# A change to a kernel

A Trainium2 kernel in raw Bass. Each change is traced through the code before it is run; then its result is given, and at the end why.

## The inputs

From the reference program:

~~~python
D_MODEL = 1024
BATCH = 1
SEQ = 256
DEPTH = 1
DEC_BATCH = 1
DEC_SEQ = 2048
PAST_LEN = 128
N_ATTN_HEADS = 4
QK_DIM = 64
V_DIM = 2 * QK_DIM
ATTN_WIDTH = N_ATTN_HEADS * V_DIM
QK_WIDTH = N_ATTN_HEADS * 2 * QK_DIM
N_FOURIER_GROUPS = 4
FOURIER_GROUP_DIM = 128
FOURIER_WIDTH = N_FOURIER_GROUPS * FOURIER_GROUP_DIM
MIX_WIDTH = ATTN_WIDTH + FOURIER_WIDTH
IN_WIDTH = 2 * QK_WIDTH + ATTN_WIDTH + FOURIER_WIDTH
D_FF = -(-8 * D_MODEL // (3 * 256)) * 256
ROPE_THETA = 10000.0
Q_BLOCK = 128
LN_EPS = 1e-5
ALPHA = (2 * DEPTH) ** 0.25
BETA = (8 * DEPTH) ** -0.25
N_MOD = 6
kernel_name = 'hymba_fnet_diffattn_deepnorm_encoder'
_drawn_inputs = setup_inputs
def setup_inputs(seed: int = 0) -> dict:
    key = jax.random.key(seed)
    ks = jax.random.split(key, 24)
    nrm = lambda k, shape, s: jax.random.normal(k, shape, jnp.float32) * s
    w_in = nrm(ks[4], (DEPTH, D_MODEL, IN_WIDTH), D_MODEL ** -0.5)
    v_scale = jnp.concatenate([jnp.ones((2 * QK_WIDTH,), jnp.float32),
                               jnp.full((ATTN_WIDTH,), BETA, jnp.float32),
                               jnp.ones((FOURIER_WIDTH,), jnp.float32)])
    w_in = w_in * v_scale
    return {
        'x_prompt': nrm(ks[0], (BATCH, SEQ, D_MODEL), 1.0),
        'x_sample': nrm(ks[1], (DEC_BATCH, DEC_SEQ, D_MODEL), 1.0),
        'c_prompt': nrm(ks[2], (BATCH, D_MODEL), 1.0),
        'c_sample': nrm(ks[3], (DEC_BATCH, D_MODEL), 1.0),
        'w_ada': nrm(ks[5], (DEPTH, D_MODEL, N_MOD * D_MODEL), 0.1 * D_MODEL ** -0.5),
        'b_ada': nrm(ks[6], (DEPTH, N_MOD * D_MODEL), 0.01),
        'w_in': w_in,
        'lambda_q1': nrm(ks[7], (DEPTH, QK_DIM), 0.1),
        'lambda_k1': nrm(ks[8], (DEPTH, QK_DIM), 0.1),
        'lambda_q2': nrm(ks[9], (DEPTH, QK_DIM), 0.1),
        'lambda_k2': nrm(ks[10], (DEPTH, QK_DIM), 0.1),
        'subln_g': 1.0 + nrm(ks[11], (DEPTH, V_DIM), 0.02),
        'w_fourier': nrm(ks[12], (DEPTH, N_FOURIER_GROUPS, FOURIER_GROUP_DIM, FOURIER_GROUP_DIM), FOURIER_GROUP_DIM ** -0.5),
        'w_out': nrm(ks[13], (DEPTH, MIX_WIDTH, D_MODEL), BETA * MIX_WIDTH ** -0.5),
        'ln1_g': 1.0 + nrm(ks[14], (DEPTH, D_MODEL), 0.02),
        'ln1_b': nrm(ks[15], (DEPTH, D_MODEL), 0.02),
        'w_gate': nrm(ks[16], (DEPTH, D_MODEL, D_FF), BETA * D_MODEL ** -0.5),
        'w_up': nrm(ks[17], (DEPTH, D_MODEL, D_FF), BETA * D_MODEL ** -0.5),
        'w_down': nrm(ks[18], (DEPTH, D_FF, D_MODEL), BETA * D_FF ** -0.5),
        'ln2_g': 1.0 + nrm(ks[19], (DEPTH, D_MODEL), 0.02),
        'ln2_b': nrm(ks[20], (DEPTH, D_MODEL), 0.02),
    }
def setup_inputs(seed=0):
    import zlib
    import numpy as np
    out = dict(_drawn_inputs(seed))
    spreads = {}
    factors = {'lambda_q1': 31.712,
     'lambda_k1': 49.64,
     'lambda_q2': 24.467,
     'lambda_k2': 38.392,
     'subln_g': 61.69,
     'ln1_g': 23.651,
     'ln1_b': 23.459,
     'ln2_g': 23.545,
     'ln2_b': 24.214,
     'w_gate': 4.852,
     'w_up': 4.733,
     'w_down': 4.731}
    for name, (base, spread) in spreads.items():
        noise = np.random.default_rng([zlib.crc32(name.encode()), seed]).standard_normal(out[name].shape)
        drawn = base * np.exp(spread * noise) if base else spread * noise
        out[name] = __import__('jax').numpy.asarray(drawn.astype(out[name].dtype))
    for name, factor in factors.items():
        out[name] = (out[name] * factor).astype(out[name].dtype)
    return out
~~~

## The kernel

This version passes the check below. Parts that the changes do not touch are left out, as marked.

~~~python
from contextlib import ExitStack
import concourse.bass as bass
from concourse import mybir
F32 = mybir.dt.float32
F32R = mybir.dt.float32r
ALU = mybir.AluOpType
ACT = mybir.ActivationFunctionType
AX_X = mybir.AxisListType.X
P = 128
D = 1024
KD = D // P
PROMPT, SAMPLE = 256, 2048
PT, ST = PROMPT // P, SAMPLE // P
NT = PT + ST
HEADS, QK, MAPS = 4, 64, 2
GROUPS = 4
WIDTH = 2048
MOD = 6 * D
# ... lines 19 to 31 left out
    def sb(self, name, shape, dt=F32):
        return self.ctx.enter_context(self.nc.sbuf_tensor(f"{self.tag}_{name}", shape, dt))
    def ps(self, name, shape, dt=F32):
        return self.ctx.enter_context(self.nc.psum_tensor(f"{self.tag}_{name}", shape, dt))
    def sem(self, name):
        self.sems.append(self.nc.alloc_semaphore(f"{self.tag}_{name}"))
        return self.sems[-1]
# ... lines 39 to 49 left out
def over_tiles(eng, body, chains=(), per_tile=()):
    body(0, 0)
    body(1, 1)
    starts = [c.base + c.n for c in chains]
    with eng.Fori(0, (NT - 4) // 2) as j:
        for c, s, k in zip(chains, starts, per_tile):
            c.base, c.n = s + 2 * k * j, 0
        body(2 + 2 * j, 0)
        body(3 + 2 * j, 1)
        for c, k in zip(chains, per_tile):
            assert c.n == 2 * k, (c.n, k)
    for c, s, k in zip(chains, starts, per_tile):
        c.base, c.n = s + (NT - 4) * k, 0
    body(NT - 2, 0)
    body(NT - 1, 1)
def at(t, n):
    return not isinstance(t, int) or t >= n
def last(t):
    return isinstance(t, int) and t == NT - 1
def modulation(nc, keep, cT, w_ada, b_ada, mod_rows, lam_in):
    with ExitStack() as ctx:
        s = Scope(nc, ctx, "mod")
        RING, HALF, NCH = 4, MOD // 2, MOD // 2 // 512
# ... lines 73 to 76 left out
        rows = s.sb("rows", [2, MOD])
# ... lines 78 to 81 left out
        cols = s.ps("cols", [P, 32, 2])
        lamb = s.ps("lamb", [P, 512])
        in_landed, c_landed, silu_done = s.sem("in_landed"), s.sem("c_landed"), s.sem("silu_done")
# ... lines 85 to 87 left out
        lam_diff, lamb_done, stored = s.sem("lam_diff"), s.sem("lamb_done"), s.sem("stored")
# ... lines 89 to 132 left out
                m = nc.tensor.transpose(cols[:, n, :], rows[:, part:part + P], keep["ident"][0:2, 0:2])
# ... lines 134 to 167 left out
def project(nc, keep, x, w_in, rope, q_d, k_d, v_d, u_d):
    with ExitStack() as ctx:
# ... lines 170 to 179 left out
        turned = s.sb("turned", [P, 2, 2, 512])
        out = s.sb("out", [P, 1, WIDTH])
        stats = s.sb("stats", [P, 2, 2, 6])
# ... lines 183 to 188 stand in the diff
        w_hi_done, w_lo_done = s.sem("w_hi_done"), s.sem("w_lo_done")
# ... lines 190 to 193 left out
        turned_done, qk_out, vu_out = s.sem("turned_done"), s.sem("qk_out"), s.sem("vu_out")
        stored = s.sem("stored")
        block = ctx.enter_context(nc.Block())
        def by_head(dram, t):
            if isinstance(t, int) and t < PT:
                return dram[HEADS * ST:].rearrange("(h i) p d -> i p h d", i=PT)[t]
            return dram[:HEADS * ST].rearrange("(h i) p d -> i p h d", i=ST)[t - PT]
        @block.sync
        def _(sp):
# ... lines 203 to 214 left out
            for k in range(KD):
# ... lines 216 to 233 stand in the diff
                act.wait_ge(h_done, t + 1)
# ... lines 235 to 240 stand in the diff
                nc.scalar.activation(w_hi[:, k, :], w_raw[:, k % 2, :], ACT.Copy).then_inc(w_hi_done, 1)
            def body(t, slot):
# ... lines 243 to 253 stand in the diff
                pool.wait_ge(var_done, t + 1)
                nc.gpsimd.tensor_tensor(mv[:, slot, 3:4], mv[:, slot, 2:3], keep["minus_half"][:], ALU.pow).then_inc(rstd_done, 1)
            def split_l(t, slot):
# ... lines 257 to 259 left out
                nc.gpsimd.tensor_tensor(h_lo[:, slot, :, :], h_raw[:], h_hi[:, slot, :, :].bitcast(F32),
                                        ALU.subtract).then_inc(hlo_done, 1)
            rstd(0, 0)
            split_l(0, 0)
            def body(t, slot):
                if not last(t):
# ... lines 266 to 272 stand in the diff
                                            ALU.add).then_inc(qk_out, 1)
            over_tiles(pool, body)
        @block.tensor
        def _(pe):
# ... lines 277 to 281 left out
                    m = nc.tensor.transpose(tp[:, k, :], x_n[:, slot, k * P:(k + 1) * P], keep["ident"][:])
                m.then_inc(tp_done, 1)
            def products(c, k, slot):
                cols = slice(c * 512, (c + 1) * 512)
                nc.tensor.matmul(acc[:, c, :], h_hi[:, slot, k, :], w_hi[:, k, cols], start=(k == 0), stop=False)
# ... lines 287 to 292 stand in the diff
                    transposes(t + 1, 1 - slot)
                pe.wait_ge(hlo_done, t + 1)
                if isinstance(t, int) and t == 0:
                    for k in range(KD):
                        pe.wait_ge(w_lo_done, k + 1)
                        for c in range(4):
                            m = products(c, k, slot)
                            if k == KD - 1:
                                m.then_inc(chunk_done[c], 1)
                    return
                for c in range(4):
                    if c < 2:
                        pe.wait_ge(turned_done, 2 * t + c - 1)
                    else:
                        pe.wait_ge(vu_out, 2 * t + c - 3)
# ... lines 308 to 314 stand in the diff
            def norm(t, slot):
                dve.wait_ge(x_landed[slot], 16 * ((t - slot) // 2 + 1) if isinstance(t, int) else x_count(t, slot))
                if at(t, 2):
# ... lines 318 to 325 left out
                nc.vector.tensor_scalar(x_n[:, slot, :], x_in[:, slot, :], mv[:, slot, 0:1], mv[:, slot, 3:4],
                                        ALU.subtract, ALU.mult).then_inc(xn_done, 1)
# ... lines 328 to 345 left out
            def body(t, slot, loads):
                if not last(t):
                    counts[1 - slot] = 16 * loads
                    norm(t + 1, 1 - slot)
                    modulate(t + 1, 1 - slot)
                if at(t, 1):
                    dve.wait_ge(qk_out, 2 * t)
                half = QK // 2
                for c in (0, 1):
                    dve.wait_ge(chunk_done[c], t + 1)
                    if c == 0:
                        dve.wait_ge(rot_landed[slot], 16 * ((t - slot) // 2 + 1) if isinstance(t, int) else rot_value[slot])
                    src = acc[:, c, :].rearrange("p (m d) -> p m d", d=QK)
                    direct = turned[:, c, 0, :].rearrange("p (m d) -> p m d", d=QK)
                    cross = turned[:, c, 1, :].rearrange("p (m d) -> p m d", d=QK)
                    def table(which, a, b):
                        return rot[:, slot, which, a:b].unsqueeze(1).to_broadcast([P, 8, b - a])
                    nc.vector.tensor_tensor(direct, src, table(0, 0, QK), ALU.mult)
                    nc.vector.tensor_tensor(cross[:, :, 0:half], src[:, :, half:QK], table(1, 0, half), ALU.mult)
                    nc.vector.tensor_tensor(cross[:, :, half:QK], src[:, :, 0:half], table(1, half, QK),
                                            ALU.mult).then_inc(turned_done, 1)
# ... lines 367 to 379 left out
class Step:
    def __init__(self, quad, c, head, n=None):
        self.quad, self.c, self.head, self.n = quad, c, head, n
        self.N = 4 * quad + c
        self.half = 2 * quad + c // 2
        self.known = isinstance(self.N, int)
        self.odd = c % 2
    def at(self, least):
        return not self.known or self.N >= least
# ... lines 389 to 391 left out
def head_steps(eng, step):
# ... lines 393 to 404 left out
    for n in range(5):
        step(Step((total + n) // 4, n % 4, HEADS - 1, ST + n))
def attention_sample(nc, keep, q_d, k_d, v_d, att_d):
# ... lines 408 to 424 stand in the diff
        peak = s.sb("peak", [P, MAPS, 4])
        sums = s.sb("sums", [P, 2, 2, MAPS])
        total = s.sb("total", [P, 4, MAPS])
# ... lines 428 to 434 left out
        sc = s.ps("sc", [P, ST * P])
        ring = s.ps("ring", [P, 2, 4, P])
        o = s.ps("o", [P, 2, 512])
        k_landed, v_landed = s.sem("k_landed"), s.sem("v_landed")
        q_landed = [s.sem("q_landed0"), s.sem("q_landed1")]
        khi_done, klo_done, vhi_done, vlo_done = (s.sem(x) for x in ("khi_done", "klo_done", "vhi_done", "vlo_done"))
        qhi_done, qsplit_done = s.sem("qhi_done"), s.sem("qsplit_done")
        ring_full, ring_read, whi_done = s.sem("ring_full"), s.sem("ring_read"), s.sem("whi_done")
# ... lines 443 to 446 left out
        ready = s.sem("ready")
# ... lines 448 to 519 stand in the diff
                quarter = part + (0 if st.odd else 2)
# ... lines 521 to 527 left out
            def turn_w(st, item, b, half):
# ... lines 529 to 546 stand in the diff
                    pe.wait_ge(z2_done, p + 1)
# ... lines 548 to 551 left out
                if second_half(st):
                    pe.wait_ge(w2_done, st.N - 1)
                    turn_w(st, 0, st.c % 2, 2)
                pv = st.at(3) and not (st.known and st.N > LAST + 2)
                if pv:
# ... lines 557 to 562 left out
                    if st.n == 3:
                        pe.wait_ge(vlo_done, 2 * st.head + 1)
                    if st.c == 0 and st.n in (None, 4):
                        pe.wait_ge(vlo_done, 2 * st.head + 2)
# ... lines 567 to 570 left out
                    weighted(st, 1)
# ... lines 572 to 579 stand in the diff
                    nc.tensor.matmul(o[:, (st.c - 5) // 2 % 2, 2 * P:4 * P], keep["ones"][:],
                                     diag[:].rearrange("p i q -> p (i q)"), start=True, stop=True).then_inc(fb_done, 1)
# ... lines 582 to 593 stand in the diff
                    if item == 2 and i == 0 and st.at(5):
                        act.wait_ge(pv_done, 2 * (t.half - 2) + 2)
# ... lines 596 to 610 stand in the diff
                    if mp == 1 and first_half(st):
                        split_w(st, 2, st.back(1), 0)
                    if not live:
                        continue
                    act.wait_ge(peak_done, 2 * st.N + mp + 1)
                    if mp == 0 and st.at(2):
                        act.wait_ge(ring_full, items(st) + 2)
                    for h in range(2):
# ... lines 619 to 626 stand in the diff
                        act.wait_ge(v_landed, 32 * (st.head + 1))
                    if st.at(16):
                        act.wait_ge(pv_done, 16 * st.head - 1 + half)
                    kts = slice(8 * half, 8 * half + 8)
                    nc.scalar.activation(v_hi[:, kts, :], v_raw[:, kts, :], ACT.Copy).then_inc(vhi_done, 1)
                if not st.odd and 4 <= (st.N if st.known else 4) and not (st.known and st.N > LAST + 2):
# ... lines 633 to 636 left out
                    nc.scalar.activation(z[:], o[:, (st.c - 4) // 2 % 2, 0:2 * P], ACT.Copy).then_inc(z_done, 1)
# ... lines 638 to 641 left out
                if not st.odd and 6 <= (st.N if st.known else 6):
                    p = st.half - 3
                    act.wait_ge(f_done, p + 1)
                    act.dma_start(att_d[p], f_out[:]).then_inc(stored, 16)
            head_steps(act, step)
            act.wait_ge(stored, 16 * LAST // 2)
# ... lines 648 to 656 stand in the diff
                live = not st.known or st.N < LAST
                if st.at(1) and not (st.known and st.N > LAST):
                    b = 1 - st.c % 2
                    pool.wait_ge(ratio_done, st.N)
                    nc.gpsimd.tensor_tensor(e[:, b, 1, HALF:], e[:, b, 1, HALF:], ratio[:, b:b + 1].to_broadcast([P, HALF]),
# ... lines 662 to 673 stand in the diff
                    kts = slice(8 * half, 8 * half + 8)
                    nc.gpsimd.tensor_tensor(v_lo[:, kts, :], v_raw[:, kts, :], v_hi[:, kts, :].bitcast(F32),
                                            ALU.subtract).then_inc(vlo_done, 1)
# ... lines 677 to 679 left out
        def _(dve):
            nc.vector.memset(halves[:], -0.5).then_inc(ready, 1)
            def highest(st, mp):
                for h in range(2):
                    dve.wait_ge(s_done, 4 * st.N + 2 * mp + h + 1)
                    if h == 0 and st.at(1):
                        dve.wait_ge(exp_done, 4 * st.N + 2 * mp - 2)
                    nc.vector.reduce_max(peak[:, mp, h:h + 1], sc[:, h * HALF:(h + 1) * HALF], AX_X)
# ... lines 688 to 696 stand in the diff
                    cols = slice(t.c % 2 * P, t.c % 2 * P + P)
                    dve.wait_ge(whi_done, ITEMS_W * st.N - 6 + item + i + 1)
# ... lines 699 to 720 stand in the diff
                    b, tt = t.c % 2, t.c
                    nc.vector.tensor_tensor(total[:, tt, :], sums[:, b, 0, :], sums[:, b, 1, :], ALU.add)
                    dve.drain()
                    nc.vector.reciprocal(ratio[:, 2:3], total[:, tt, 1:2])
                    dve.drain()
                    nc.vector.tensor_scalar(ratio[:, b:b + 1], ratio[:, 2:3], total[:, tt, 0:1], keep["neg_lam"][:, 0:1],
                                            ALU.mult, ALU.mult).then_inc(ratio_done, 1)
                    dve.drain()
                    nc.vector.scalar_tensor_tensor(e[:, b, 0, 0:HALF], e[:, b, 1, 0:HALF], ratio[:, b:b + 1],
                                                   e[:, b, 0, 0:HALF], ALU.mult, ALU.add).then_inc(w_done, 1)
# ... lines 731 to 757 left out
                if st.odd and 5 <= (st.N if st.known else 5):
# ... lines 759 to 762 left out
                    for i in range(2):
                        m = nc.vector.tensor_scalar(diag[:, i, :], keep["ident"][:], var[:, 3, i:i + 1],
                                                    var[:, 5, i:i + 1], ALU.mult, ALU.mult)
# ... lines 766 to 790 stand in the diff
        peak = s.sb("peak", [P, U, MAPS])
        bias = s.sb("bias", [P, U, MAPS])
        sums = s.sb("sums", [P, U, MAPS])
# ... lines 794 to 796 left out
        var = s.sb("var", [P, 7, U])
        halves = s.sb("halves", [P, U])
        diag = s.sb("diag", [P, U, P])
# ... lines 800 to 806 stand in the diff
        var_done, pow_done, diag_done = s.sem("var_done"), s.sem("pow_done"), s.sem("diag_done")
        fb_done, f_done, stored = s.sem("fb_done"), s.sem("f_done"), s.sem("stored")
        block = ctx.enter_context(nc.Block())
# ... lines 810 to 827 stand in the diff
                for mp in range(MAPS):
                    ins = nc.scalar.activation(e[:, u, mp, :], bank[:, u, mp * 256:mp * 256 + 256], ACT.Exp,
                                               bias=bias[:, u, mp:mp + 1], scale=QK ** -0.5,
                                               accum_out=sums[:, u, mp:mp + 1])
                ins.then_inc(exp_done, 1)
            for h in range(HEADS):
                act.wait_ge(w_turned, h + 1)
                nc.scalar.activation(w_hi[:, h, :, :].rearrange("p t q -> p (t q)"), bank[:, h, :], ACT.Copy).then_inc(whi_done, 1)
# ... lines 836 to 841 left out
        def _(pool):
            pool.wait_ge(var_done, 1)
# ... lines 844 to 870 stand in the diff
                for i in range(4):
                    m = nc.tensor.transpose(bank[:, h, i * P:(i + 1) * P], e[:, 2 * h + i % 2, 0, i // 2 * P:i // 2 * P + P],
                                            keep["ident"][:])
                m.then_inc(w_turned, 1)
            pe.wait_ge(lo_done, 3)
            for h in range(HEADS):
                pe.wait_ge(wlo_done, h + 1)
                pe.wait_ge(exp_done, U)
# ... lines 879 to 884 left out
            pe.wait_ge(z2_done, HEADS)
# ... lines 886 to 893 left out
        @block.vector
# ... lines 895 to 909 stand in the diff
                dve.wait_ge(s_done, u + 1)
                nc.vector.reduce_max(peak[:, u, :], bank[:, u, :].rearrange("p (m k) -> p m k", m=MAPS), AX_X)
            dve.drain()
            nc.vector.tensor_scalar(bias[:], peak[:], -(QK ** -0.5), None, ALU.mult).then_inc(peak_done, 1)
            dve.wait_ge(exp_done, U)
            nc.vector.reciprocal(ratio[:, 0, :], sums[:, :, 1])
            nc.vector.tensor_scalar(var[:, 0, :], sums[:, :, 0], keep["lam_scale"][:, 0:1], None, ALU.mult)
            dve.drain()
# ... lines 918 to 938 left out
                m = nc.vector.tensor_scalar(diag[:, u, :], keep["ident"][:], var[:, 4, u:u + 1], var[:, 6, u:u + 1],
                                            ALU.mult, ALU.mult)
# ... lines 941 to 945 left out
def fourier_sample(nc, keep, u_d, w_f, chan, tab_s, four_d):
    with ExitStack() as ctx:
# ... lines 948 to 966 left out
        bank = s.ps("bank", [P, 8, 512])
# ... lines 968 to 975 left out
        middle, stored = s.sem("middle"), s.sem("stored")
# ... lines 977 to 979 left out
        def _(sp):
# ... lines 981 to 992 left out
            for g in range(GROUPS):
                sp.wait_ge(combined, GROUPS + 1 + g + 1)
                for half in range(2):
                    cols = slice(half * SAMPLE // 2, (half + 1) * SAMPLE // 2)
# ... lines 997 to 1134 left out
        bank = s.ps("bank", [P, 8, 512])
        landed, hi_done, lo_done, chan_done = s.sem("landed"), s.sem("hi_done"), s.sem("lo_done"), s.sem("chan_done")
        sums_done, shi_done, slo_done = s.sem("sums_done"), s.sem("shi_done"), s.sem("slo_done")
        mixed, f_done, stored = s.sem("mixed"), s.sem("f_done"), s.sem("stored")
# ... lines 1139 to 1366 left out
                        m = nc.tensor.transpose(tp[:, k, :], x1_n[:, slot, k * P:(k + 1) * P], keep["ident"][:])
# ... lines 1368 to 1416 left out
def ffn(nc, keep, h2_d, x1_d, w_gu, w_dn, mod_rows, ln_g, ln_b, y):
    with ExitStack() as ctx:
        s = Scope(nc, ctx, "ffn")
        BLOCKS, TILES, PARTS = NT // BLOCK_TILES, BLOCK_TILES, FT // 2
        HALF = TILES * P // 2
# ... lines 1422 to 1600 left out
        def _(pe):
            def step(b, part, G):
                for i in range(2):
                    U = 2 * G + i
                    pe.wait_ge(wlo_done[i], G + 1)
                    for c in range(2):
# ... lines 1607 to 1610 left out
                        tokens = slice(c * HALF, (c + 1) * HALF)
                        for which, done in ((0, g_done), (1, u_done)):
                            dst = gu[:, c, which, 0:HALF]
                            for k in range(KD):
                                cols = slice((which * KD + k) * P, (which * KD + k + 1) * P)
# ... lines 1616 to 1620 left out
                for m_ in range(BANKS):
# ... lines 1622 to 1628 left out
                    tokens = slice(m_ // 2 * P, (m_ // 2 + 1) * P)
                    for i in range(2):
                        cols = slice(i * D + m_ % 2 * 512, i * D + (m_ % 2 + 1) * 512)
# ... lines 1632 to 1637 left out
        def _(dve):
# ... lines 1639 to 1692 left out
            dve.drain()
            for T in range(NT - TILES, NT):
                finish(T)
def layer(nc, debug, a):
    def scratch(name, shape):
        kind = "ExternalOutput" if debug else "Internal"
# ... lines 1699 to 1705 stand in the diff
    x1_d = scratch("scr_x1_d", [NT, P, D])
    h2_d = scratch("scr_h2_d", [NT, P, KD * P])
    with ExitStack() as ctx:
        s = Scope(nc, ctx, "keep")
        keep = {
            "ident": s.sb("ident", [P, P]), "ones": s.sb("ones", [P, P]), "minus_half": s.sb("minus_half", [P, 1]),
            "mod": s.sb("mod", [P, 32, 2]), "neg_lam": s.sb("neg_lam", [P, 4]), "lam_scale": s.sb("lam_scale", [P, 1]),
            "subln": s.sb("subln", [P, 1]), "subln_g": s.sb("subln_g", [P, 1]),
            "ident_in": a["ident"], "subln_in": a["subln_g"],
        }
# ... lines 1716 to 1723 left out
def constants():
# ... lines 1725 to 1734 left out
    for par in range(2):
        turn = 2 * np.pi * (np.outer(n, 2 * np.arange(SAMPLE // 4) + par) % SAMPLE) / SAMPLE
# ... lines 1737 to 1739 left out
    turn = 2 * np.pi * (np.outer(m, m) % PROMPT) / PROMPT
    tab_p = np.concatenate([np.cos(turn), -np.sin(turn)], 1).astype(np.float32) / np.float32((PROMPT * P) ** 0.5)
    c = np.arange(P)
    turn = 2 * np.pi * (np.outer(c, c) % P) / P
# ... lines 1744 to 1773 left out
~~~

## The check

Each version is built for the chip and then run in the instruction-level simulator with its race detector on. The run must end, and the outputs must be finite and agree with the reference within bounds. A version can fail by a data race, a semaphore race, a deadlock, NaN or inf, wrong values, a read of memory that it has not written, or a refusal by the build. The simulator fills memory that was never written with NaN and refuses most reads of bytes that still belong to an earlier tile.

## Change 1, to the kernel above

~~~diff
--- before.py
+++ after.py
@@ -183,6 +183,9 @@
         mv = s.sb("mv", [P, 2, 4])
         tp = s.ps("tp", [P, KD, P])
         acc = s.ps("acc", [P, 4, 512])
+        qk_tp = s.ps("qk_tp", [P, 2, HEADS, P])
+        qk_cols = s.sb("qk_cols", [P, 2, HEADS, P])
+        qk_tp_done, qk_copied, qk_stored = s.sem("qk_tp_done"), s.sem("qk_copied"), s.sem("qk_stored")
         x_landed = [s.sem("x_landed0"), s.sem("x_landed1")]
         rot_landed = [s.sem("rot_landed0"), s.sem("rot_landed1")]
         w_landed = [s.sem("w_landed0"), s.sem("w_landed1")]
@@ -216,18 +219,30 @@
                 if k >= 2:
                     sp.wait_ge(w_lo_done, k - 1)
                 sp.dma_start(w_raw[:, k % 2, :], w_in[k * P:(k + 1) * P, :]).then_inc(w_landed[k % 2], 16)
-            def body(t, slot):
+            def store_qk(t, pair, i):
+                sp.wait_ge(qk_copied, t)
+                for n, dram in enumerate((q_d, k_d)):
+                    sp.dma_start(dram.rearrange("(h g) c (i q) -> g i c h q", h=HEADS, i=2)[pair][i],
+                                 qk_cols[:, n, :, :]).then_inc(qk_stored, 16)
+            def body(t, slot, pair):
                 if not (isinstance(t, int) and t >= NT - 2):
                     load(t + 2, slot)
                     load_rot(t + 2, slot)
-                sp.wait_ge(qk_out, 2 * t + 2)
-                sp.dma_start(by_head(q_d, t), out[:, 0, 0:512].rearrange("p (h d) -> p h d", h=HEADS)).then_inc(stored, 16)
-                sp.dma_start(by_head(k_d, t), out[:, 0, 512:1024].rearrange("p (h d) -> p h d", h=HEADS)).then_inc(stored, 16)
+                if at(t, 1):
+                    store_qk(t, pair if slot else pair - 1, 1 - slot)
                 sp.wait_ge(vu_out, 2 * t + 2)
                 sp.dma_start(by_head(v_d, t), out[:, 0, 1024:1536].rearrange("p (h d) -> p h d", h=HEADS)).then_inc(stored, 16)
                 sp.dma_start(u_d[t], out[:, 0, 1536:2048]).then_inc(stored, 16)
-            over_tiles(sp, body)
-            sp.wait_ge(stored, 64 * NT)
+            body(0, 0, 0)
+            body(1, 1, 0)
+            with sp.Fori(0, (NT - 4) // 2) as j:
+                body(2 + 2 * j, 0, 1 + j)
+                body(3 + 2 * j, 1, 1 + j)
+            body(NT - 2, 0, NT // 2 - 1)
+            body(NT - 1, 1, NT // 2 - 1)
+            store_qk(NT, NT // 2 - 1, 1)
+            sp.wait_ge(stored, 32 * NT)
+            sp.wait_ge(qk_stored, 32 * NT)
         @block.scalar
         def _(act):
             def split_h(t, slot):
@@ -235,6 +250,11 @@
                 if at(t, 2):
                     act.wait_ge(chunk_done[3], t - 1)
                 nc.scalar.activation(h_hi[:, slot, :, :], h_raw[:], ACT.Copy).then_inc(hhi_done, 1)
+            def copy_qk(t):
+                act.wait_ge(qk_tp_done, t)
+                if at(t, 2):
+                    act.wait_ge(qk_stored, 32 * (t - 1))
+                nc.scalar.activation(qk_cols[:], qk_tp[:], ACT.Copy).then_inc(qk_copied, 1)
             split_h(0, 0)
             for k in range(KD):
                 act.wait_ge(w_landed[k % 2], 16 * (k // 2 + 1))
@@ -243,11 +263,13 @@
                 if not last(t):
                     split_h(t + 1, 1 - slot)
                 if at(t, 1):
-                    act.wait_ge(stored, 64 * t)
+                    copy_qk(t)
+                    act.wait_ge(stored, 32 * t)
                 for c in (2, 3):
                     act.wait_ge(chunk_done[c], t + 1)
                     nc.scalar.activation(out[:, 0, c * 512:(c + 1) * 512], acc[:, c, :], ACT.Copy).then_inc(vu_out, 1)
             over_tiles(act, body)
+            copy_qk(NT)
         @block.gpsimd
         def _(pool):
             def rstd(t, slot):
@@ -266,7 +288,7 @@
                     rstd(t + 1, 1 - slot)
                     split_l(t + 1, 1 - slot)
                 if at(t, 1):
-                    pool.wait_ge(stored, 64 * t)
+                    pool.wait_ge(qk_tp_done, t)
                 for c in (0, 1):
                     pool.wait_ge(turned_done, 2 * t + c + 1)
                     nc.gpsimd.tensor_tensor(out[:, 0, c * 512:(c + 1) * 512], turned[:, c, 0, :], turned[:, c, 1, :],
@@ -287,6 +309,13 @@
                 nc.tensor.matmul(acc[:, c, :], h_hi[:, slot, k, :], w_lo[:, k, cols], start=False, stop=False)
                 return nc.tensor.matmul(acc[:, c, :], h_lo[:, slot, k, :], w_hi[:, k, cols], start=False,
                                         stop=(k == KD - 1))
+            def turn_qk(t):
+                pe.wait_ge(qk_out, 2 * t)
+                if at(t, 2):
+                    pe.wait_ge(qk_copied, t - 1)
+                for n in range(2 * HEADS):
+                    m = nc.tensor.transpose(qk_tp[:, n // HEADS, n % HEADS, :], out[:, 0, n * P:(n + 1) * P], keep["ident"][:])
+                m.then_inc(qk_tp_done, 1)
             transposes(0, 0)
             def body(t, slot):
                 if not last(t):
@@ -308,7 +337,10 @@
                     for k in range(KD):
                         m = products(c, k, slot)
                     m.then_inc(chunk_done[c], 1)
+                    if c == 0:
+                        turn_qk(t)
             over_tiles(pe, body)
+            turn_qk(NT)
         @block.vector
         def _(dve):
             chain = Chain(dve)
@@ -408,17 +440,15 @@
     with ExitStack() as ctx:
         s = Scope(nc, ctx, "att")
         LAST = HEADS * ST
-        ITEMS_Q, ITEMS_K, ITEMS_W = 2, 8, 4
+        ITEMS_W = 4
         HALF = ST // 2 * P
-        k_raw = s.sb("k_raw", [P, ST, MAPS, QK])
+        k_raw = s.sb("k_raw", [P, MAPS, ST * P])
         v_raw = s.sb("v_raw", [P, ST, P])
-        k_split = s.sb("k_split", [P, ST, MAPS, 2 * QK], F32R)
-        k_t = s.sb("k_t", [P, MAPS, ST, P], F32R)
+        k_t = s.sb("k_t", [P, MAPS, ST * P], F32R)
         v_hi = s.sb("v_hi", [P, ST, P], F32R)
         v_lo = s.sb("v_lo", [P, ST, P], F32R)
-        q_raw = s.sb("q_raw", [P, 2, 2, MAPS, QK])
-        q_split = s.sb("q_split", [P, 2, MAPS, 3 * QK], F32R)
-        q_t = s.sb("q_t", [P, 4, MAPS, 2, P], F32R)
+        q_raw = s.sb("q_raw", [P, 2, MAPS, 2 * P])
+        q_t = s.sb("q_t", [P, 2, 2, MAPS, 2 * P], F32R)
         e = s.sb("e", [P, 2, MAPS, ST * P])
         w_hi = s.sb("w_hi", [P, 2, ST, 2 * P], F32R)
         w_lo = s.sb("w_lo", [P, 2, ST, 2 * P], F32R)
@@ -448,72 +478,72 @@
         ratio_done, w2_done = s.sem("ratio_done"), s.sem("w2_done")
         stored = s.sem("stored")
         def items(st):
-            return 2 * ITEMS_Q + ITEMS_K * (st.head + 1) + ITEMS_W * st.N - 6 + 2 * st.half
+            return ITEMS_W * st.N - 6
         def second_half(st):
             return st.at(2) and not (st.known and st.N > LAST + 1)
         def first_half(st):
             return st.at(1) and not (st.known and st.N > LAST)
-        def items_before(st):
-            if st.n == 0:
-                return 2 * ITEMS_Q + ITEMS_K * st.head + (ITEMS_W * st.N - 6 + 2 * st.half if st.at(1) else 0)
-            return items(st)
         block = ctx.enter_context(nc.Block())
         @block.sync
         def _(sp):
-            def load_q(m, slot):
+            def load_q(m, index, slot):
                 if not isinstance(m, int) or m >= 2:
                     sp.wait_ge(qsplit_done, m - 1)
-                sp.dma_start(q_raw[:, slot, :, :, :].rearrange("p i m d -> p i (m d)"),
-                             q_d.rearrange("(m i) p d -> m p i d", i=2)[m]).then_inc(q_landed[slot], 16)
+                for half in range(2):
+                    sp.dma_start(q_raw[half * QK:(half + 1) * QK, slot, :, :],
+                                 q_d.rearrange("p (m c) q -> p c m q", m=MAPS)[index]).then_inc(q_landed[slot], 16)
             def load_kv(head):
                 if not isinstance(head, int):
-                    sp.wait_ge(klo_done, head)
-                for half in range(2):
-                    kts = slice(half * ST // 2, (half + 1) * ST // 2)
-                    sp.dma_start(k_raw[:, kts, :, :].rearrange("p t m d -> p t (m d)"),
-                                 k_d[:LAST].rearrange("(h t) p d -> h p t d", t=ST)[head][:, kts]).then_inc(k_landed, 16)
+                    sp.wait_ge(klo_done, 4 * head)
+                for mp in range(MAPS):
+                    for half in range(2):
+                        src = k_d.rearrange("(h g) (m c) q -> h m c g q", h=HEADS, m=MAPS)[head][mp][:, 1:]
+                        sp.dma_start(k_raw[half * QK:(half + 1) * QK, mp, :].rearrange("c (g q) -> c g q", q=2 * P),
+                                     src).then_inc(k_landed, 16)
                 if not isinstance(head, int):
                     sp.wait_ge(vlo_done, 2 * head)
                 for half in range(2):
                     kts = slice(half * ST // 2, (half + 1) * ST // 2)
                     sp.dma_start(v_raw[:, kts, :],
                                  v_d[:LAST].rearrange("(h t) p d -> h p t d", t=ST)[head][:, kts]).then_inc(v_landed, 16)
-            load_q(0, 0)
+            load_q(0, 1, 0)
             load_kv(0)
-            load_q(1, 1)
+            load_q(1, 2, 1)
             with sp.Fori(1, HEADS) as head:
-                load_q(8 * head - 6, 0)
-                load_q(8 * head - 5, 1)
+                load_q(8 * head - 6, 9 * head - 6, 0)
+                load_q(8 * head - 5, 9 * head - 5, 1)
                 load_kv(head)
-                with sp.Fori(0, 3) as j:
-                    load_q(8 * head - 4 + 2 * j, 0)
-                    load_q(8 * head - 3 + 2 * j, 1)
-            with sp.Fori(0, 4) as j:
-                load_q(LAST // 2 - 6 + 2 * j, 0)
-                load_q(LAST // 2 - 5 + 2 * j, 1)
+                with sp.Fori(0, 2) as j:
+                    load_q(8 * head - 4 + 2 * j, 9 * head - 4 + 2 * j, 0)
+                    load_q(8 * head - 3 + 2 * j, 9 * head - 3 + 2 * j, 1)
+                load_q(8 * head, 9 * head + 1, 0)
+                load_q(8 * head + 1, 9 * head + 2, 1)
+            with sp.Fori(0, 3) as j:
+                load_q(LAST // 2 - 6 + 2 * j, LAST // 2 - 2 + 2 * j, 0)
+                load_q(LAST // 2 - 5 + 2 * j, LAST // 2 - 1 + 2 * j, 1)
+            for i in range(2):
+                load_q(LAST // 2 + i, LAST // 2 + 2 + i, i)
         @block.tensor
         def _(pe):
             def turn(r, slot, blocks):
                 if not isinstance(r, int) or r >= 2:
                     pe.wait_ge(ring_read, r - 1)
                 for i, b in enumerate(blocks):
-                    m = nc.tensor.transpose(ring[:, slot, i, :], b if b.dtype == F32 else b.bitcast(F32), keep["ident"][:])
+                    m = nc.tensor.transpose(ring[:, slot, i, :], b, keep["ident"][:])
                 m.then_inc(ring_full, 1)
-            def turn_q(r, slot, m):
-                pe.wait_ge(qsplit_done, m + 1)
-                for i in range(2):
-                    turn(r + i, (slot + i) % 2, [q_split[:, i, mp, QK * o_:QK * o_ + 2 * QK] for mp in range(MAPS)
-                                                 for o_ in range(2)])
             def scores(st, mp):
                 for h in range(2):
                     x = 4 * st.N + 2 * mp + h
                     if not st.known or x >= 2:
                         pe.wait_ge(exp_done, x - 1)
+                    if st.n == 0:
+                        pe.wait_ge(klo_done, 4 * st.head + 2 * mp + h + 1)
                     for c in (2 * h, 2 * h + 1):
                         cols = slice(c * 512, (c + 1) * 512)
-                        keys = k_t[:, mp, :, :].rearrange("p t k -> p (t k)")[:, cols]
-                        nc.tensor.matmul(sc[:, cols], q_t[:, st.c, mp, 0, :], keys, start=True, stop=False)
-                        m = nc.tensor.matmul(sc[:, cols], q_t[:, st.c, mp, 1, :], keys, start=False, stop=True)
+                        tokens = slice(st.odd * P, st.odd * P + P)
+                        nc.tensor.matmul(sc[:, cols], q_t[:, st.c // 2, 0, mp, tokens], k_t[:, mp, cols], start=True, stop=False)
+                        m = nc.tensor.matmul(sc[:, cols], q_t[:, st.c // 2, 1, mp, tokens], k_t[:, mp, cols],
+                                             start=False, stop=True)
                     m.then_inc(s_done, 1)
             def weighted(st, part):
                 p_slot = (st.c - 3) // 2 % 2
@@ -529,18 +559,11 @@
                 for i in range(2):
                     first = 4 * (half + i)
                     turn(items(st) + item + i, i, [e[:, b, 0, kt * P:(kt + 1) * P] for kt in range(first, first + 4)])
-            for m in range(2):
-                turn_q(2 * m, 0, m)
             def step(st):
-                if st.n == 0:
-                    r = items_before(st)
-                    pe.wait_ge(klo_done, st.head + 1)
-                    for i in range(ITEMS_K):
-                        mp, t = i // 4, i % 4 * 4
-                        turn(r + i, i % 2, [k_split[:, t + b, mp, :] for b in range(4)])
-                    pe.wait_ge(ring_read, r + ITEMS_K)
                 live = not st.known or st.N < LAST
                 if live:
+                    if not st.odd:
+                        pe.wait_ge(qsplit_done, st.half + 1)
                     scores(st, 0)
                 if st.odd and 5 <= (st.N if st.known else 5):
                     p = st.half - 2
@@ -572,8 +595,6 @@
                 if first_half(st):
                     pe.wait_ge(w_done, st.N)
                     turn_w(st, 2, 1 - st.c % 2, 0)
-                    if st.odd:
-                        turn_q(items(st) + ITEMS_W, 0, st.half + 2)
                 if st.odd and 5 <= (st.N if st.known else 5):
                     p = st.half - 2
                     pe.wait_ge(diag_done, p + 1)
@@ -582,12 +603,11 @@
             head_steps(pe, step)
         @block.scalar
         def _(act):
-            def split_q(slot, landed, turned):
+            def split_q(slot, landed):
                 act.wait_ge(q_landed[slot], landed)
-                if turned is not None:
-                    act.wait_ge(ring_full, turned)
-                nc.scalar.activation(q_split[:, :, :, 0:QK], q_raw[:, slot, :, :, :], ACT.Copy)
-                nc.scalar.activation(q_split[:, :, :, 2 * QK:3 * QK], q_raw[:, slot, :, :, :], ACT.Copy).then_inc(qhi_done, 1)
+                for form in range(2):
+                    m = nc.scalar.activation(q_t[:, slot, form, :, :], q_raw[:, slot, :, :], ACT.Copy)
+                m.then_inc(qhi_done, 1)
             def split_w(st, item, t, half):
                 for i in range(2):
                     act.wait_ge(ring_full, items(st) + item + i + 1)
@@ -596,15 +616,17 @@
                     kt = 4 * (half + i)
                     nc.scalar.activation(w_hi[:, t.c // 2, kt:kt + 4, t.c % 2 * P:t.c % 2 * P + P],
                                          ring[:, i, :, :], ACT.Copy).then_inc(whi_done, 1)
-            split_q(0, 16, None)
-            split_q(1, 16, ITEMS_Q)
+            split_q(0, 32)
+            split_q(1, 32)
             def step(st):
                 live = not st.known or st.N < LAST
                 if st.n == 0 and live:
-                    act.wait_ge(k_landed, 32 * (st.head + 1))
+                    act.wait_ge(k_landed, 64 * (st.head + 1))
                     if st.at(1):
                         act.wait_ge(s_done, 4 * st.N)
-                    nc.scalar.activation(k_split[:, :, :, 0:QK], k_raw[:], ACT.Copy).then_inc(khi_done, 1)
+                    for i in range(4):
+                        cols = slice(i % 2 * HALF, (i % 2 + 1) * HALF)
+                        nc.scalar.activation(k_t[:, i // 2, cols], k_raw[:, i // 2, cols], ACT.Copy).then_inc(khi_done, 1)
                 if second_half(st):
                     split_w(st, 0, st.back(2), 2)
                 for mp in range(MAPS):
@@ -619,8 +641,8 @@
                         cols = slice(h * HALF, (h + 1) * HALF)
                         nc.scalar.activation(e[:, st.c % 2, mp, cols], sc[:, cols], ACT.Exp, bias=peak[:, mp, 2:3],
                                              scale=QK ** -0.5, accum_out=sums[:, st.c % 2, h, mp:mp + 1]).then_inc(exp_done, 1)
-                if live and not st.odd:
-                    split_q(st.c // 2, 16 * (st.quad + 2), items_before(st))
+                if live and st.odd:
+                    split_q(st.c // 2, 32 * (st.quad + 2))
                 if live and st.n in (1, 2):
                     half = st.n - 1
                     if half == 0:
@@ -648,9 +670,14 @@
         @block.gpsimd
         def _(pool):
             def split_q(m, slot):
+                pool.drain()
                 pool.wait_ge(qhi_done, m + 1)
-                nc.gpsimd.tensor_tensor(q_split[:, :, :, QK:2 * QK], q_raw[:, slot, :, :, :],
-                                        q_split[:, :, :, 0:QK].bitcast(F32), ALU.subtract).then_inc(qsplit_done, 1)
+                for form in range(2):
+                    rows = slice(QK - form * QK, 2 * QK - form * QK)
+                    m_ = nc.gpsimd.tensor_tensor(q_t[rows, slot, form, :, :], q_raw[rows, slot, :, :],
+                                                 q_t[rows, slot, form, :, :].bitcast(F32), ALU.subtract)
+                m_.then_inc(qsplit_done, 1)
+                pool.drain()
             split_q(0, 0)
             split_q(1, 1)
             def step(st):
@@ -662,12 +689,12 @@
                                             ALU.mult)
                     pool.drain()
                     nc.gpsimd.tensor_tensor(e[:, b, 0, HALF:], e[:, b, 0, HALF:], e[:, b, 1, HALF:], ALU.add).then_inc(w2_done, 1)
-                if live and not st.odd:
-                    split_q(st.half + 2, st.c // 2)
                 if st.odd and 5 <= (st.N if st.known else 5):
                     p = st.half - 2
                     pool.wait_ge(var_done, p + 1)
                     nc.gpsimd.tensor_tensor(var[:, 3, :], var[:, 2, :], halves[:], ALU.pow).then_inc(pow_done, 1)
+                if live and st.odd:
+                    split_q(st.half + 2, st.c // 2)
                 if live and st.n in (1, 2):
                     half = st.n - 1
                     pool.wait_ge(vhi_done, 2 * st.head + half + 1)
@@ -688,9 +715,11 @@
                 dve.drain()
                 nc.vector.tensor_scalar(peak[:, mp, 2:3], peak[:, mp, 0:1], peak[:, mp, 1:2], -(QK ** -0.5),
                                         ALU.max, ALU.mult).then_inc(peak_done, 1)
-            def copy_item(r, dst, slot):
-                dve.wait_ge(ring_full, r + 1)
-                nc.vector.tensor_copy(dst, ring[:, slot, :, :]).then_inc(ring_read, 1)
+            def split_k(st, i):
+                dve.wait_ge(khi_done, 4 * st.head + i + 1)
+                cols = slice(i % 2 * HALF, (i % 2 + 1) * HALF)
+                nc.vector.tensor_tensor(k_t[QK:, i // 2, cols], k_raw[QK:, i // 2, cols], k_t[QK:, i // 2, cols].bitcast(F32),
+                                        ALU.subtract).then_inc(klo_done, 1)
             def split_w(st, item, t, half):
                 for i in range(2):
                     kt = 4 * (half + i)
@@ -699,22 +728,18 @@
                     nc.vector.tensor_tensor(w_lo[:, t.c // 2, kt:kt + 4, cols], ring[:, i, :, :],
                                             w_hi[:, t.c // 2, kt:kt + 4, cols].bitcast(F32),
                                             ALU.subtract).then_inc(ring_read, 1)
-            for t in range(4):
-                copy_item(t, q_t[:, t, :, :, :].rearrange("p m o q -> p (m o) q"), t % 2)
             def step(st):
                 live = not st.known or st.N < LAST
                 if st.n == 0 and live:
-                    r = items_before(st)
-                    dve.wait_ge(khi_done, st.head + 1)
-                    nc.vector.tensor_tensor(k_split[:, :, :, QK:2 * QK], k_raw[:], k_split[:, :, :, 0:QK].bitcast(F32),
-                                            ALU.subtract).then_inc(klo_done, 1)
-                    for i in range(ITEMS_K):
-                        mp, t = i // 4, i % 4 * 4
-                        copy_item(r + i, k_t[:, mp, t:t + 4, :], i % 2)
+                    split_k(st, 0)
+                    split_k(st, 1)
                 if live:
                     highest(st, 0)
                 if second_half(st):
                     split_w(st, 0, st.back(2), 2)
+                if st.n == 0 and live:
+                    split_k(st, 2)
+                    split_k(st, 3)
                 if st.at(1) and not (st.known and st.N > LAST):
                     t = st.back(1)
                     dve.wait_ge(exp_done, 4 * st.N)
@@ -766,25 +791,18 @@
                     m.then_inc(diag_done, 1)
                 if first_half(st):
                     split_w(st, 2, st.back(1), 0)
-                    if st.odd:
-                        for i in range(2):
-                            tile_slot = (st.c + 3 + i) % 4
-                            copy_item(items(st) + ITEMS_W + i,
-                                      q_t[:, tile_slot, :, :, :].rearrange("p m o q -> p (m o) q"), i % 2)
             head_steps(dve, step)
 def attention_prompt(nc, keep, q_d, k_d, v_d, att_d):
     with ExitStack() as ctx:
         s = Scope(nc, ctx, "atp")
         FIRST, U = HEADS * ST, HEADS * PT
-        q_raw = s.sb("q_raw", [P, U, MAPS, QK])
-        k_raw = s.sb("k_raw", [P, U, MAPS, QK])
+        q_raw = s.sb("q_raw", [P, MAPS, HEADS, 2 * P])
+        k_raw = s.sb("k_raw", [P, MAPS, HEADS, 2 * P])
         v_raw = s.sb("v_raw", [P, U, P])
-        q_split = s.sb("q_split", [P, U, MAPS, 3 * QK], F32R)
-        k_split = s.sb("k_split", [P, U, MAPS, 2 * QK], F32R)
         v_hi = s.sb("v_hi", [P, U, P], F32R)
         v_lo = s.sb("v_lo", [P, U, P], F32R)
-        q_t = s.sb("q_t", [P, U, 4, P], F32R)
-        k_t = s.sb("k_t", [P, HEADS, MAPS, PT * P], F32R)
+        q_t = s.sb("q_t", [P, 2, MAPS, HEADS, 2 * P], F32R)
+        k_t = s.sb("k_t", [P, MAPS, HEADS, 2 * P], F32R)
         e = s.sb("e", [P, U, MAPS, PT * P])
         w_hi = s.sb("w_hi", [P, HEADS, PT, 2 * P], F32R)
         w_lo = s.sb("w_lo", [P, HEADS, PT, 2 * P], F32R)
@@ -800,7 +818,6 @@
         f_out = s.sb("f_out", [P, HEADS, 2 * P])
         bank = s.ps("bank", [P, 8, 512])
         in_landed, hi_done, lo_done = s.sem("in_landed"), s.sem("hi_done"), s.sem("lo_done")
-        turned, copied = s.sem("turned"), s.sem("copied")
         s_done, peak_done, exp_done, w_done = s.sem("s_done"), s.sem("peak_done"), s.sem("exp_done"), s.sem("w_done")
         w_turned, whi_done, wlo_done = s.sem("w_turned"), s.sem("whi_done"), s.sem("wlo_done")
         pv_done, z2_done, x_done = s.sem("pv_done"), s.sem("z2_done"), s.sem("x_done")
@@ -810,18 +827,20 @@
         @block.sync
         def _(sp):
             for dst, src in ((k_raw, k_d), (q_raw, q_d)):
-                sp.dma_start(dst[:].rearrange("p u m d -> p u (m d)"),
-                             src[FIRST:FIRST + U].rearrange("u p d -> p u d")).then_inc(in_landed, 16)
+                for mp in range(MAPS):
+                    for half in range(2):
+                        sp.dma_start(dst[half * QK:(half + 1) * QK, mp, :, :],
+                                     src.rearrange("(h g) (m c) q -> g m c h q", h=HEADS, m=MAPS)[0][mp]).then_inc(in_landed, 16)
             sp.dma_start(v_raw[:], v_d[FIRST:FIRST + U].rearrange("u p d -> p u d")).then_inc(in_landed, 16)
             sp.wait_ge(f_done, HEADS)
             sp.dma_start(att_d[FIRST // 2:FIRST // 2 + HEADS].rearrange("h p q -> p h q"), f_out[:]).then_inc(stored, 16)
             sp.wait_ge(stored, 16)
         @block.scalar
         def _(act):
-            act.wait_ge(in_landed, 48)
-            nc.scalar.activation(k_split[:, :, :, 0:QK], k_raw[:], ACT.Copy).then_inc(hi_done, 1)
-            nc.scalar.activation(q_split[:, :, :, 0:QK], q_raw[:], ACT.Copy)
-            nc.scalar.activation(q_split[:, :, :, 2 * QK:], q_raw[:], ACT.Copy).then_inc(hi_done, 1)
+            act.wait_ge(in_landed, 16 * 9)
+            nc.scalar.activation(k_t[:], k_raw[:], ACT.Copy).then_inc(hi_done, 1)
+            nc.scalar.activation(q_t[:, 0], q_raw[:], ACT.Copy)
+            nc.scalar.activation(q_t[:, 1], q_raw[:], ACT.Copy).then_inc(hi_done, 1)
             nc.scalar.activation(v_hi[:], v_raw[:], ACT.Copy).then_inc(hi_done, 1)
             act.wait_ge(peak_done, 1)
             for u in range(U):
@@ -844,27 +863,13 @@
             nc.gpsimd.tensor_tensor(var[:, 4, :], var[:, 3, :], halves[:], ALU.pow).then_inc(pow_done, 1)
         @block.tensor
         def _(pe):
-            pe.wait_ge(lo_done, 1)
-            for h in range(HEADS):
-                for i in range(4):
-                    m = nc.tensor.transpose(bank[:, h, i * P:(i + 1) * P], k_split[:, 2 * h + i % 2, i // 2, :].bitcast(F32),
-                                            keep["ident"][:])
-                m.then_inc(turned, 1)
             pe.wait_ge(lo_done, 2)
-            for u in range(U):
-                b = (4 + u) % 8
-                if u >= 4:
-                    pe.wait_ge(copied, u - 3)
-                for i in range(4):
-                    m = nc.tensor.transpose(bank[:, b, i * P:(i + 1) * P],
-                                            q_split[:, u, i // 2, QK * (i % 2):QK * (i % 2) + 2 * QK].bitcast(F32), keep["ident"][:])
-                m.then_inc(turned, 1)
-            pe.wait_ge(copied, HEADS + U)
             for u in range(U):
                 for mp in range(MAPS):
                     dst = bank[:, u, mp * 256:mp * 256 + 256]
-                    nc.tensor.matmul(dst, q_t[:, u, 2 * mp, :], k_t[:, u // 2, mp, :], start=True, stop=False)
-                    m = nc.tensor.matmul(dst, q_t[:, u, 2 * mp + 1, :], k_t[:, u // 2, mp, :], start=False, stop=True)
+                    tokens = slice(u % 2 * P, u % 2 * P + P)
+                    nc.tensor.matmul(dst, q_t[:, 0, mp, u // 2, tokens], k_t[:, mp, u // 2, :], start=True, stop=False)
+                    m = nc.tensor.matmul(dst, q_t[:, 1, mp, u // 2, tokens], k_t[:, mp, u // 2, :], start=False, stop=True)
                 m.then_inc(s_done, 1)
             for h in range(HEADS):
                 pe.wait_ge(w_done, 2 * h + 2)
@@ -895,15 +900,10 @@
         def _(dve):
             nc.vector.memset(halves[:], -0.5)
             dve.wait_ge(hi_done, 1)
-            nc.vector.tensor_tensor(k_split[:, :, :, QK:], k_raw[:], k_split[:, :, :, 0:QK].bitcast(F32), ALU.subtract).then_inc(lo_done, 1)
+            nc.vector.tensor_tensor(k_t[QK:], k_raw[QK:], k_t[QK:].bitcast(F32), ALU.subtract).then_inc(lo_done, 1)
             dve.wait_ge(hi_done, 2)
-            nc.vector.tensor_tensor(q_split[:, :, :, QK:2 * QK], q_raw[:], q_split[:, :, :, 0:QK].bitcast(F32), ALU.subtract).then_inc(lo_done, 1)
-            for h in range(HEADS):
-                dve.wait_ge(turned, h + 1)
-                nc.vector.tensor_copy(k_t[:, h, :, :].rearrange("p m k -> p (m k)"), bank[:, h, :]).then_inc(copied, 1)
-            for u in range(U):
-                dve.wait_ge(turned, HEADS + u + 1)
-                nc.vector.tensor_copy(q_t[:, u, :, :].rearrange("p i q -> p (i q)"), bank[:, (4 + u) % 8, :]).then_inc(copied, 1)
+            nc.vector.tensor_tensor(q_t[QK:, 0], q_raw[QK:], q_t[QK:, 0].bitcast(F32), ALU.subtract)
+            nc.vector.tensor_tensor(q_t[:QK, 1], q_raw[:QK], q_t[:QK, 1].bitcast(F32), ALU.subtract).then_inc(lo_done, 1)
             dve.wait_ge(hi_done, 3)
             nc.vector.tensor_tensor(v_lo[:], v_raw[:], v_hi[:].bitcast(F32), ALU.subtract).then_inc(lo_done, 1)
             for u in range(U):
@@ -1699,7 +1699,8 @@
         return nc.dram_tensor(name, shape, F32, kind=kind).ap()
     tiles = HEADS * NT
     mod_rows = scratch("scr_mod_rows", [2, MOD])
-    q_d, k_d, v_d = (scratch("scr_" + n, [tiles, P, P]) for n in ("q_d", "k_d", "v_d"))
+    q_d, k_d = (scratch("scr_" + n, [tiles // 2, P, 2 * P]) for n in ("q_d", "k_d"))
+    v_d = scratch("scr_v_d", [tiles, P, P])
     u_d = scratch("scr_u_d", [NT, P, 512])
     att_d = scratch("scr_att_d", [tiles // 2, P, 2 * P])
     four_d = scratch("scr_four_d", [GROUPS, P, NT * P])
~~~

### Trace

1. Hunks in order.
   - `project`, buffers: new PSUM `qk_tp`, SBUF `qk_cols`, three semaphores.
   - `project`, sync: `store_qk` replaces the q/k stores; `stored` falls to 32 per tile.
   - `project`, other engines: scalar gains `copy_qk`, gpsimd waits on `qk_tp_done`, tensor gains `turn_qk`.
   - `attention_sample`: q and k arrive as columns, the splits go into `q_t` and `k_t`, and `items` loses its q/k terms.
   - `attention_prompt`: same layout, transposes removed.
   - `layer`: `q_d`, `k_d` become [36, 128, 256].

2. PSUM in `project`. `tp` is 8·128·4 = 4 KiB, `acc` 8 KiB, `qk_tp` 2·4·128·4 = 4 KiB: 16 KiB, all eight banks with none shared. `qk_cols` adds 4 KiB of SBUF; the total cannot be formed because declarations are left out.

3. Does `store_qk` address the right tile? t=1: slot 1, pair 0, i=0, which is tile 0. t=2: pair 1-1=0, i=1, tile 1. In the loop t=2+2j stores pair j, i=1, and t=3+2j stores pair 1+j, i=0. The tail `store_qk(NT, 8, 1)` stores tile 17. Pair 0 is the prompt (PT=2). The view "g i c h q"[pair][i] is [c,h,q] = [128,4,128], matching `qk_cols[:, n, :, :]`. Transposing `out[:, 0, n*P:(n+1)*P]` puts map·64+d on the partitions.

4. Are `out`, `qk_tp` and `qk_cols` guarded?
   - `turn_qk(t)` waits `qk_out >= 2t`, both chunks of tile t-1, and `qk_copied >= t-1`, so the old `qk_tp` content has been read.
   - gpsimd rewrites the q/k columns of `out` after `qk_tp_done >= t`, which is `turn_qk(t)`, their only reader now.
   - `copy_qk(t)` waits `qk_tp_done >= t` and `qk_stored >= 32(t-1)`, all stores of tiles up to t-2. Later stores need `qk_copied >= t`, so no foreign increment fills that count.
   - `stored >= 32t` before tile t's v/u copies: the next stores need `vu_out >= 2t+2`, which those copies produce.
   - Sync ends on 32·18 for both counts, closing DRAM before attention.

5. Does `project` cycle? At t=5 tensor issues chunk 0, then waits `qk_out >= 10` from gpsimd body(4). That needs `turned_done >= 10` (vector on chunks 0 and 1 of tile 4, already issued) and `qk_tp_done >= 4` (tensor body(4)). `qk_copied >= 4` comes from scalar body(4), which needs `qk_stored >= 96`, issued in sync body(3). All look backwards. t=0 returns before the chunk loop, so the first turn is t=1; the last is `turn_qk(18)` with `copy_qk(18)`.

6. Indices in `load_q`. Pair m lives at 9·(m//8)+1+m%8. m=0,1 give 1,2. Head 1: m=2,3 give 3,4; the loop gives m=4..7 at 5..8; m=8,9 at 10,11. Head 3 ends with m=25 at 29. The tail m=26..31 uses 30..35, and the spare m=32,33 reread 34,35, in bounds of 36. For k, `[:, 1:]` skips the prompt pair and leaves [64,8,256], equal to the destination; tokens come in natural order for `k_t`.

7. Landing counts. q has two DMAs per load, so 32; scalar waits `32 * (st.quad + 2)`. At step 63 (quad 15, c=3) that is 544 = 17 loads in slot 1 (m=1,3,...,33). k has four DMAs, 64 per head. A slot reloads only after `qsplit_done >= m-1`, and k only after `klo_done >= 4*head`; both follow the full landing wait.

8. Is the split right? `k_t` rows 0-63 keep hi and rows 64-127 become lo. `q_t` form 0 is [hi; lo], as rows = slice(64,128) is subtracted; form 1 is [lo; hi]. The products give hi·hi + lo·lo and hi·lo + lo·hi, the complete product. Each subtraction starts all its operands at the same partition, 0 or 64, in SBUF, so the VectorE hazard with inputs in different quadrants, which the Trainium skill describes, does not arise.

9. Can scalar overwrite `q_t` or `k_t` in use? At odd N, `split_q` follows the exponentials, which waited `peak_done >= 2N+2`; that follows `s_done >= 4N+4`. All score matmuls of steps N-1 and N on that slot have completed. Tensor then waits `qsplit_done >= half+1` at the even step: N=4 needs 3, given by m=2 split at step 1. `k_t` is rewritten after `s_done >= 4N`; each score half waits `4*head+2*mp+h+1`, matching scalar and vector chunk i with map i//2 and half i%2.

10. gpsimd `split_q` reads what scalar wrote after `qhi_done >= m+1`; the two forms touch different bytes. Moved after the pow, it cannot hold up that step's `pow_done`, which vector needs before the `diag` writes.

11. The k split at n=0: vector does chunks 0 and 1, `highest(st, 0)`, `split_w`, then chunks 2 and 3. Could map 1 starve? `split_w` needs `whi_done`, which needs `turn_w` item 0 on tensor. If `scores(st, 1)` preceded that turn, there would be a cycle. The call lies in left-out lines; the printed ones show no such order. The other inputs are earlier: scalar writes all four hi chunks first.

12. Ring counts. `items` = 4N-6. N=1: items 2,3 are r=0,1. N=2: r=2,3 then 4,5. N=3: 6,7 then 8,9. Contiguous and even, so slots i=0,1 match r%2. Vector's `whi_done` target uses the same expression, and `ring_read` now comes only from `split_w`. Scalar's `items(st)+2` still covers the second-half turns that free `e`. Some waits ahead of `weighted` are left out.

13. Sync progress: `load_kv(1)` waits `klo_done >= 4` (step 0) and `vlo_done >= 2` (step 2); m=4 is needed only at step 5. `load_kv(2)` needs steps 16-18; m=12 is needed at step 21.

14. Prompt: 8+1 DMAs give 144, as waited. `lo_done` is k=1, q=2, v=3, with the second q subtraction carrying the increment; VectorE is strict FIFO by the Trainium skill. Tensor waits 2, then writes banks 0-7 with no earlier user. Head u//2 and token half u%2 match the layout.

15. No fault follows from the printed lines. The riskiest new access is scalar's in-place refill of `q_t`, closed by the `peak_done` wait; the residual risk is the hidden place of `scores(st, 1)` and the unsummed SBUF of `project`. The forecast is a pass.

Verdict before the run: it passes the check (chance of passing: 80 in 100).

### Result

The version passed the check.

## Why change 1 passed

A near version failed with a data race:

~~~text
RaceCondition: Serialization hazard (Pool instruction with Q7 core 0 reading SBUF partitions 64-79 then Pool instruction with Q7 core 4 reading SBUF partitions 64-79): the earlier instruction is Pool instruction #80 and engine Pool is only synchronized with Pool instructions through #79 when the current instruction issues; two Q7 cores both reading, or both writing, the same 16 SBUF partitions at the same time can corrupt data and hang the Pool engine (seen on trn2 hardware). Make the Pool engine wait for the earlier instruction's completion before it issues the current one.
Earlier instruction:
[cut]
~~~

From that version to this one:

~~~diff
--- before.py
+++ after.py
@@ -671,4 +671,5 @@
         def _(pool):
             def split_q(m, slot):
+                pool.drain()
                 pool.wait_ge(qhi_done, m + 1)
                 for form in range(2):
@@ -677,4 +678,5 @@
                                                  q_t[rows, slot, form, :, :].bitcast(F32), ALU.subtract)
                 m_.then_inc(qsplit_done, 1)
+                pool.drain()
             split_q(0, 0)
             split_q(1, 1)
~~~

The easiest break is on Pool. `split_q` now subtracts half the partitions at a time: `rows = slice(QK - form * QK, 2 * QK - form * QK)` gives 64-127 for form 0 and 0-63 for form 1. Pool cores are counted from the operand's start partition, so in form 0 core 0 works on partitions 64-79. In a full-width instruction, such as the multiply on `e[:, b, 1, HALF:]` or the `v_lo` subtraction, core 4 has them.

The near version, without the two `pool.drain()` lines, failed on exactly this: core 0 reading 64-79 in #80, then core 4 reading 64-79. The earlier instruction is likely a form 0 subtraction, the later a full-width one. The drain after `m_.then_inc(qsplit_done, 1)` orders that direction. The drain before `qhi_done` orders the reverse, a full-width instruction followed by form 0; no run shows that direction alone. `qhi_done` is incremented by scalar and says nothing about the Pool instructions just before `split_q`.

The two forms need no drain between them: their partitions are disjoint.

The rule on two cores sharing 16 partitions comes from the message. The Trainium skill's GPSIMD reference adds that consecutive Pool instructions are not a barrier between cores.

The trace in hindsight. The forecast was right, but no step closed the real risk. Step 10 checked that "the two forms touch different bytes", which is true, but neither it nor step 1 mentioned the added `pool.drain()` lines or the core collision with the full-width neighbours.

Step 15 is false in "The riskiest new access is scalar's in-place refill of `q_t`". The near version shows it was the half-height Pool subtraction.

The counts recompute: 544 for 17 loads, pair indices 30 to 35, ring items 0 to 9, 144 for nine DMAs. Step 11 rested on the hidden place of `scores(st, 1)` and step 12 left the waits ahead of `weighted` open; the pass shows no deadlock or race there in the simulator. It also settles that `project` fitted in SBUF. Nothing was run on a chip.

To carry over. When a Pool instruction is cut to a partition range that does not start at 0, recount its cores from that start and look for a completion wait or drain between it and the Pool instructions on either side that cover the same partitions with other cores.
